# A change to a kernel

A Trainium2 kernel in raw Bass. Each change is traced through the code before it is run; then its result is given, and at the end why.

## The inputs

From the reference program:

~~~python
D_MODEL = 1024
BATCH = 1
SEQ = 256
DEPTH = 2
N_MIXERS = 2
HEAD_DIM = 64
MEM_LEN = 256
MEM_HEADS = 4
MIX_HEADS = D_MODEL // HEAD_DIM - MEM_HEADS
SWA_Q_HEADS = MIX_HEADS
SWA_KV_HEADS = MIX_HEADS // 4
WINDOW = 128
BLOCK = 128
DIFF_HEADS = MIX_HEADS // 2
DIFF_V_DIM = 2 * HEAD_DIM
N_EXPERTS = 64
TOP_K = 8
N_GROUPS = 8
TOPK_GROUPS = 4
EXPERT_HIDDEN = D_MODEL // 4
SHARED_HIDDEN = D_MODEL // 4
ROUTED_SCALE = 2.5
MOE_BLOCK = 256
DN_ALPHA = (2.0 * DEPTH) ** 0.25
DN_BETA = (8.0 * DEPTH) ** -0.25
LN_EPS = 1e-5
NEG = -1e30
kernel_name = 'hybrid_swa_sink_diffattn_memxattn_moe_deepnorm'
_drawn_inputs = setup_inputs
def setup_inputs(seed: int = 0) -> dict:
    key = jax.random.key(seed)
    ks = jax.random.split(key, 24)
    D = D_MODEL
    n_a = (DEPTH + 1) // 2
    n_b = DEPTH // 2
    sd = D ** -0.5
    nrm = lambda k, shape, scale: jax.random.normal(k, shape, jnp.float32) * scale
    qa, kva = SWA_Q_HEADS * HEAD_DIM, SWA_KV_HEADS * HEAD_DIM
    qb, vb = DIFF_HEADS * 2 * HEAD_DIM, DIFF_HEADS * DIFF_V_DIM
    mq = MEM_HEADS * HEAD_DIM
    w_in_a = jnp.concatenate([nrm(ks[0], (n_a, D, qa + kva), sd),
                              nrm(ks[1], (n_a, D, kva), sd * DN_BETA),
                              nrm(ks[2], (n_a, D, mq), sd)], axis=-1)
    w_in_b = jnp.concatenate([nrm(ks[3], (n_b, D, 2 * qb), sd),
                              nrm(ks[4], (n_b, D, vb), sd * DN_BETA),
                              nrm(ks[5], (n_b, D, mq), sd)], axis=-1)
    w_mem_kv = jnp.concatenate([nrm(ks[6], (DEPTH, D, mq), sd),
                                nrm(ks[7], (DEPTH, D, mq), sd * DN_BETA)], axis=-1)
    return {
        'x': nrm(ks[8], (BATCH, SEQ, D), 1.0),
        'mem': nrm(ks[9], (BATCH, MEM_LEN, D), 1.0),
        'w_in_a': w_in_a,
        'sinks': nrm(ks[10], (n_a, SWA_Q_HEADS), 0.5),
        'w_in_b': w_in_b,
        'lambda_qk': nrm(ks[11], (n_b, 4, HEAD_DIM), 0.1),
        'subln_g': 1.0 + nrm(ks[12], (n_b, DIFF_V_DIM), 0.02),
        'w_mem_kv': w_mem_kv,
        'w_out': nrm(ks[13], (DEPTH, D, D), sd * DN_BETA),
        'ln_g': 1.0 + nrm(ks[14], (DEPTH, 2, D), 0.02),
        'ln_b': nrm(ks[15], (DEPTH, 2, D), 0.02),
        'w_router': nrm(ks[16], (DEPTH, D, N_EXPERTS), sd),
        'router_bias': nrm(ks[17], (DEPTH, N_EXPERTS), 0.01),
        'w_gate': nrm(ks[18], (DEPTH, N_EXPERTS, D, EXPERT_HIDDEN), sd),
        'w_up': nrm(ks[19], (DEPTH, N_EXPERTS, D, EXPERT_HIDDEN), sd),
        'w_down': nrm(ks[20], (DEPTH, N_EXPERTS, EXPERT_HIDDEN, D), EXPERT_HIDDEN ** -0.5 * DN_BETA),
        'w_shared_gate': nrm(ks[21], (DEPTH, D, SHARED_HIDDEN), sd),
        'w_shared_up': nrm(ks[22], (DEPTH, D, SHARED_HIDDEN), sd),
        'w_shared_down': nrm(ks[23], (DEPTH, SHARED_HIDDEN, D), SHARED_HIDDEN ** -0.5 * DN_BETA),
    }
def setup_inputs(seed=0):
    import zlib
    import numpy as np
    out = dict(_drawn_inputs(seed))
    spreads = {}
    factors = {'sinks': 2.99, 'subln_g': 3.894}
    for name, (base, spread) in spreads.items():
        noise = np.random.default_rng([zlib.crc32(name.encode()), seed]).standard_normal(out[name].shape)
        drawn = base * np.exp(spread * noise) if base else spread * noise
        out[name] = __import__('jax').numpy.asarray(drawn.astype(out[name].dtype))
    for name, factor in factors.items():
        out[name] = (out[name] * factor).astype(out[name].dtype)
    return out
~~~

## The kernel

This version passes the check below. Parts that the changes do not touch are left out, as marked.

~~~python
import math
from contextlib import ExitStack
import numpy as np
import concourse.bass as bass
from concourse import mybir
F32 = mybir.dt.float32
BF16 = mybir.dt.bfloat16
F32R = mybir.dt.float32r
I32 = mybir.dt.int32
ALU = mybir.AluOpType
ACT = mybir.ActivationFunctionType
AX_X = mybir.AxisListType.X
P = 128
D = 1024
# ... lines 15 to 19 left out
MIX_HEADS = D // HD - MEM_HEADS
KV_HEADS = MIX_HEADS // 4
DIFF_HEADS = MIX_HEADS // 2
NE = 64
NGROUP = 8
PER_GROUP = NE // NGROUP
TOPK_GROUPS = 4
HID = D // 4
# ... lines 28 to 33 left out
KT = D // P
TT = SEQ // P
FT = HID // P
SLOTS = 64
TILE_SLOTS = SLOTS // TT
NO_SLOT = 1.0e6
RING = 4
SLOT_F32 = 3 * KT * HID
PAIRS = NE // 2
UNROLL = RING // 2
STEPS = PAIRS // UNROLL
OCTET = 8
OCT_PAIRS = OCTET // 2
OCTETS = NE // OCTET
RES_PAIR = 16
RES_STEP = RES_PAIR // UNROLL
RES_OCTET = RES_PAIR // OCT_PAIRS
# ... lines 51 to 64 left out
def build_trunk(nc, x_in, mem_in, w_in_a, sinks, w_in_b, lambda_qk, subln_g, w_mem_kv, w_out, ln_g, ln_b,
# ... lines 66 to 71 left out
        [("mem", 2 * pair + h, n, 0) for pair in range(MEM_HEADS // 2) for n in range(TT) for h in range(2)]
        + [("self", h, n, c) for h in range(DIFF_HEADS) for n in range(TT) for c in range(2)],
    ]
    def keys_of(job):
        return MEM if job[0] == "mem" else (job[2] + 1) * P
    def has_product(layer, job):
        return layer == 0 or job[0] == "mem" or job[3] == 1
    products = [[j for j, job in enumerate(jobs[l]) if has_product(l, job)] for l in range(DEPTH)]
    plan = [
# ... lines 81 to 93 stand in the diff
        for name, who, where in plan[l]:
            G[l, name] = len(readers)
            readers += who
            bank_no += where
    slot_table = [
        [("in1", 0), ("in0", 1), ("memkv", 2), ("out0", 3), ("shared", 1), ("out1", 0)],
        [("memkv", 2), ("in1", 3), ("in0", 0), ("in3", 2), ("in2", 1), ("out0", 2), ("out1", 1), ("shared", 0)],
    ]
    first_experts = [(0, 1, 2, 3), (1, 0, 3, 2)]
    downs_behind = [{"out0": (0, 1), "shared": (3,), "out1": (2,)}, {"in2": (0,), "out1": (3,), "shared": (2,)}]
# ... lines 104 to 112 left out
    assert NE % RING == 0
    with ExitStack() as ctx:
        def sb(name, shape, dt=F32):
            return ctx.enter_context(nc.sbuf_tensor(name, shape, dt))
        named = {}
        def sem(name):
            if name not in named:
                named[name] = ctx.enter_context(nc.semaphore(name))
            return named[name]
        ring = sb("ring", [P, RING, SLOT_F32])
        home = sb("home", [P, 2, KT * HID])
        x = sb("x", [P, TT, D])
        xT = sb("xT", [P, KT, SEQ])
        memT = sb("memT", [P, KT, MEM])
        acc = sb("acc", [P, TT, D])
        lnrow = sb("lnrow", [P, 2, D])
        work_at = nc.sbuf_base
        work = sb("work", [P, 9216])
        xhalf_at = nc.sbuf_base
        xhalf = sb("xhalf", [P, 2, TT, D], F32R)
        def over(name, shape, at, dt=F32):
            return nc.alloc_sbuf_tensor_at(name, shape, dt, offset=at)
        qT = work[:, 0:1536].rearrange("p (t n) -> p t n", n=SEQ)
        kT = work[:, 1536:3072].rearrange("p (t n) -> p t n", n=SEQ)
        v = work[:, 3072:4608].rearrange("p (t n) -> p t n", n=768)
        qmT = work[:, 4608:5120].rearrange("p (t n) -> p t n", n=SEQ)
        kmT = work[:, 5120:5632].rearrange("p (t n) -> p t n", n=MEM)
        vm = work[:, 5632:6144].rearrange("p (t n) -> p t n", n=MEM_HEADS * HD)
        mixT = work[:, 6144:8192].rearrange("p (t n) -> p t n", n=SEQ)
        heads = over("heads", [P, TT, 768], xhalf_at + 8192)
        memnat = over("memnat", [P, TT, D], xhalf_at + 8192)
        xg = work[:, 0:4096].rearrange("p (k s) -> p k s", k=KT)
        hidrow = work[:, 4096:4352]
        hT = [work[:, c:c + 256].rearrange("p (f s) -> p f s", f=FT) for c in (4352, 8960)]
        sg = work[:, 4608:4864]
        yhalf = over("yhalf", [P, 2, D], work_at + 4 * 5120, F32R)
# ... lines 149 to 157 stand in the diff
        prob = [scratch[:, 1028 + i * 257:1028 + (i + 1) * 257] for i in range(3)] + [work[:, 8192:8449]]
        soft = [over(f"soft{i}", [P, 256], xhalf_at + 1024 * i) for i in range(3)] + [work[:, 8450:8706]]
        softT = [over(f"softT{i}", [P, 2, P], xhalf_at + 4096 + 1024 * i) for i in range(2)]
        negmax = sb("negmax", [P, 32])
        rowsum = sb("rowsum", [P, 32])
        rden = sb("rden", [P, 32])
        ident = sb("ident", [P, P])
        ident_bf = sb("ident_bf", [P, P], BF16)
        ones = sb("ones", [P, P], BF16)
        zeros = sb("zeros", [P, 512], BF16)
        before = sb("before", [P, P], BF16)
# ... lines 169 to 174 left out
        biasrow = sb("biasrow", [P, DEPTH, NE])
        lamrow = sb("lamrow", [P, 4, HD])
        sublnrow = sb("sublnrow", [P, 2 * HD])
        lamv = sb("lamv", [P, 8])
        lamp = sb("lamp", [P, 2, HD])
        eps = sb("eps", [P, 1])
        stats = sb("stats", [P, TT, 2, 6])
        mv = sb("mv", [P, TT, 2])
        std = sb("std", [P, TT, 1])
        rstd = sb("rstd", [P, TT, 1])
        hsq, hstd, hrstd = (lamrow[:, i, 0:12] for i in range(3))
# ... lines 186 to 194 stand in the diff
        cmp2 = sb("cmp2", [P, TT, NGROUP, NGROUP])
        grank = sb("grank", [P, TT, NGROUP])
        gmask = sb("gmask", [P, TT, NGROUP])
# ... lines 198 to 204 stand in the diff
        slot_parts = sb("slot_parts", [P, 2 * TT, 3])
        gsum = sb("gsum", [P, TT])
        grec = sb("grec", [P, TT])
        rank = sb("rank", [P, TT, NE])
        cmax = sb("cmax", [P, 1])
        more = sb("more", [P, 3])
        nround = sb("nround", [P, 1])
        nround_i = sb("nround_i", [P, DEPTH], I32)
        banks = [ctx.enter_context(nc.psum_tensor(f"bank{i}", [P, 512], F32)) for i in range(8)]
        yb = banks[0:2]
# ... lines 215 to 224 stand in the diff
            return w.rearrange("(p f) n -> p f n", f=FT)
        def item_loads(it):
            l, name = it
            s = ring[:, slot_of[it], :]
            if name == "memkv" and l == 1:
                view = item_view(it, 512)
                return [(view[:, :, c:c + 256], by_row_run(w_mem_kv[l])[:, :, c:c + 256]) for c in (0, 256)]
            if name == "memkv":
                return [(s[:, 0:KT * 512].rearrange("p (k n) -> p k n", k=KT), by_row_run(w_mem_kv[l]))]
            if name == "shared":
# ... lines 235 to 249 left out
        def expert_loads(s, g, u, dn):
            n = KT * HID
            return [(s[:, 0:n].rearrange("p (k n) -> p k n", k=KT), by_row_run(g)),
                    (s[:, n:2 * n].rearrange("p (k n) -> p k n", k=KT), by_row_run(u)),
                    (s[:, 2 * n:3 * n].rearrange("p (f n) -> p f n", f=FT), by_row_pair(dn))]
        def item_view(it, n):
            return ring[:, slot_of[it], 0:KT * n].rearrange("p (k n) -> p k n", k=KT)
        def expert_view(slot):
            n = KT * HID
            s = ring[:, slot, :]
            return (s[:, 0:2 * n].rearrange("p (j k f) -> p k j f", j=2, k=KT),
                    s[:, 2 * n:3 * n].rearrange("p (f n) -> p f n", f=FT))
        def last_group(it):
            l, name = it
            return G[l, {"memkv": "vm", "in0": "q2" if l == 0 else "q5", "in1": "qm" if l == 0 else "k5", "in2": "vd", "in3": "qm",
                         "out0": "y2", "out1": "y3"}[name]]
        def resident_view(part, e):
            if part == 2:
                return x[:] if e == 0 else memT[:].rearrange("p (f j) n -> p f (j n)", f=FT)
            if part == 0:
                return home[:, e, :].rearrange("p (k n) -> p k n", k=KT)
            if e == 0:
                return lnrow[:].rearrange("p i (k n) -> p (i k) n", n=HID)
# ... lines 273 to 275 left out
        def used(sp, it):
            if it[1] == "shared":
# ... lines 278 to 285 left out
        def evacuated(eng, g):
            eng.wait_ge(sem("read_by_" + readers[g]), readers[:g + 1].count(readers[g]))
        def bank_free(pe, g):
            earlier = [o for o in range(g) if bank_no[o] == bank_no[g]]
            if earlier:
                evacuated(pe, earlier[-1])
# ... lines 292 to 295 left out
        def bank_at(g):
            return banks[bank_no[g]]
        def score_bank(s):
            return banks[4 + s % 2]
# ... lines 300 to 308 left out
        def _(sp):
# ... lines 310 to 330 left out
            def reload_down(l, units, i, b, kept=False):
                sp.wait_ge(sem(f"down_done_{l}"), 2 * units)
                for e in range(2):
                    if kept and kept_down(l, e):
                        sp.sem_inc(sem(f"down_landed{2 * b + e}_{l}"), 16)
# ... lines 336 to 346 left out
            def reload_gate(l, units, i, b, kept=False):
                sp.wait_ge(sem(f"gated_{l}"), units)
                for k in (2 * b, 2 * b + 1):
                    if kept:
                        sp.sem_inc(sem(f"gate_landed{k}_{l}"), 16)
                    else:
                        expert(l, i, k, 0)
            def reload_up(l, units, i, b, kept=False):
                sp.wait_ge(sem(f"hidden_{l}"), units)
                for k in (2 * b, 2 * b + 1):
                    if kept:
                        sp.sem_inc(sem(f"up_landed{k}_{l}"), 16)
# ... lines 359 to 366 left out
            rows = [(lamrow[:], lambda_qk[0].rearrange("(o a) b -> o a b", o=1).broadcast_to([P, 4, HD])),
                    (sublnrow[:], subln_g.broadcast_to([P, 2 * HD])),
                    (biasrow[:], router_bias.rearrange("(o a) b -> o a b", o=1).broadcast_to([P, DEPTH, NE]))]
            rows += [(wr[:, l], by_row_run(w_router[l])) for l in range(DEPTH)]
            assert len(rows) == ROWS
            def load_norm(n, extra):
                sp.wait_ge(sem(f"hidden_{n // 2}"), extra * PAIRS + (RES_PAIR + 1))
                for i, w in enumerate((ln_g, ln_b)):
                    sp.dma_start(lnrow[:, i, :], w[n // 2, n % 2:n % 2 + 1, :].broadcast_to([P, D])).then_inc(sem(f"lnrow{n}"), 16)
            extra = None
            for l in range(DEPTH):
                for k, it in enumerate(pre[l]):
                    if previous[it] is not None:
                        used(sp, previous[it])
                    elif l > 0:
                        last_user = (slot_of[it] - expert_slot0[l - 1]) % RING
                        sp.wait_ge(sem(f"down_done_{l - 1}"), extra * NE + (NE - RING + 2 * (last_user // 2) + 2))
                    load(it)
                    if l == 0 and k == RING - 1:
                        for dst, src in rows:
                            sp.dma_start(dst, src).then_inc(sem("rows"), 16)
                        for i, w in enumerate((ln_g, ln_b)):
                            sp.dma_start(lnrow[:, i, :], w[0, 0:1, :].broadcast_to([P, D])).then_inc(sem("lnrow0"), 16)
# ... lines 390 to 394 left out
                for n, k in enumerate(first_experts[l]):
# ... lines 396 to 402 left out
                    if n == 2:
# ... lines 404 to 408 left out
                        filled(sp, G[l, "xr1"] + 1)
# ... lines 410 to 417 left out
                with sp.Fori(1, RES_STEP - 1) as i:
# ... lines 419 to 426 left out
                with sp.Fori(RES_STEP, STEPS - 2) as i:
# ... lines 428 to 438 left out
                with sp.If(extra > 0):
                    with sp.Fori(0, extra) as r:
# ... lines 441 to 443 left out
                        for e in range(2):
                            sp.sem_inc(sem(f"down_rest{e}_{l}"), 16)
                        reload(l, before + 2, 0, 1)
                        reload_down(l, before + 1, 0, 0)
                        with sp.Fori(1, RES_STEP) as i:
# ... lines 449 to 456 left out
                        with sp.Fori(RES_STEP + 1, STEPS) as i:
# ... lines 458 to 465 left out
            for t in range(TT - 1):
                sp.wait_ge(sem("normed"), 2 * TT * DEPTH - TT + t + 1)
                store(t, slice(0, D))
            sp.wait_ge(sem("half_normed"), 1)
            store(TT - 1, slice(0, D // 2))
            sp.wait_ge(sem("normed"), 2 * TT * DEPTH)
            store(TT - 1, slice(D // 2, D))
            sp.wait_ge(sem("out"), 16 * (TT + 1))
        @block.gpsimd
        def _(pool):
# ... lines 476 to 482 left out
            step(pool.memset(ident[:], 0.0))
            step(pool.affine_select(out=ident[:], in_=ident[:], compare_op=ALU.not_equal, fill=1.0, base=0,
                                    pattern=[[-1, P]], channel_multiplier=1))
            step(pool.tensor_copy(ident_bf[:], ident[:]))
# ... lines 487 to 553 left out
        def _(pe):
            pe.wait_ge(sem("const"), IDENT)
            def turn_rows(src, g, t, half):
                bank_free(pe, g)
                for k in range(4):
                    last = pe.transpose(bank_at(g)[:, k * P:(k + 1) * P], src[:, t, 4 * half + k:D:KT], ident[:])
# ... lines 560 to 572 left out
            for l in range(DEPTH):
                def tiles(name, w, c0, moving, first, last, n=2):
                    g = G[l, name]
                    if first == 0:
                        bank_free(pe, g)
                    for u in range(first, last):
# ... lines 579 to 583 left out
                def memory_keys(first, last):
                    tiles("km", item_view((l, "memkv"), 512), 0, memT, first, last)
                def memory_values(first, last):
                    g = G[l, "vm"]
                    if first == 0:
                        bank_free(pe, g)
                    for u in range(first, last):
# ... lines 591 to 617 left out
                if l == 0:
# ... lines 619 to 622 left out
                    for n in range(4):
                        evacuated(pe, G[l, "x"] + n)
# ... lines 625 to 639 left out
                    for name in ("k0", "k1", "v", "q0"):
                        evacuated(pe, G[0, name])
                else:
# ... lines 643 to 649 left out
                    for n in range(4):
                        evacuated(pe, G[1, "x"] + n)
# ... lines 652 to 656 left out
                    for name in ("km", "vm", "qm"):
                        evacuated(pe, G[1, name])
                def filler_0(i):
# ... lines 660 to 681 left out
                    elif i == 8:
                        landed(pe, (0, "memkv"))
                        for n in range(4):
                            evacuated(pe, G[0, "mem"] + n)
# ... lines 686 to 766 left out
                def scores(pair):
                    if l == 0 and pair[0] in (8, 16):
                        evacuated(pe, G[0, "q1" if pair[0] == 8 else "q2"])
                    elif l == 0 and pair[0] == 24:
                        evacuated(pe, G[0, "qm"])
                        evacuated(pe, G[0, "km"])
                    elif l == 1 and pair[0] in (8, 16, 24, 28):
                        tile = {8: "0", 16: "1", 24: "4", 28: "5"}[pair[0]]
                        evacuated(pe, G[1, "k" + tile])
                        evacuated(pe, G[1, "q" + tile])
# ... lines 777 to 789 left out
                def turn(j):
# ... lines 791 to 796 left out
                    for t in range(keys_of(jobs[l][j]) // P):
                        last = pe.transpose(banks[6 + m % 2][:, t * P:(t + 1) * P], soft[s % NBUF][:, t * P:(t + 1) * P], ident[:])
                    last.then_inc(sem("turning"), 1)
                def values(pair):
                    if l == 0 and pair[0] == 24:
                        evacuated(pe, G[0, "vm"])
                    elif l == 1 and pair[0] in (8, 10, 20, 22):
                        evacuated(pe, G[1, {8: "va", 10: "vb", 20: "vc", 22: "vd"}[pair[0]]])
# ... lines 805 to 810 left out
                    for t in range(nt):
                        for i, j in enumerate(pair):
                            kind, h, n, c = jobs[l][j]
                            bank, probs = banks[2 + (m0 + i) % 2], softT[(m0 + i) % 2][:, t, :]
# ... lines 815 to 843 left out
                else:
                    g = G[l, "heads"]
                    def turn_heads(n):
                        bank_free(pe, g + n)
                        for c in range(4):
                            h, t = (4 * n + c) // 2, c % 2
                            pe.wait_ge(sem("heads_normed"), 4 * n + c + 1)
                            last = pe.transpose(bank_at(g + n)[:, c * P:(c + 1) * P], heads[:, t, h * P:(h + 1) * P], ident[:])
# ... lines 852 to 856 left out
                    for n in range(2):
                        evacuated(pe, g + n)
# ... lines 859 to 862 left out
                    evacuated(pe, g + 2)
# ... lines 864 to 869 left out
                it = (l, "shared")
                wgu = expert_view(slot_of[it])[0]
                def shared_part(t, j, ks=range(KT)):
                    for k in ks:
                        last = pe.matmul(shared_gu[t][j], xT[:, k, t * P:(t + 1) * P], wgu[:, k, j, :],
                                         start=(k == 0), stop=(k == KT - 1))
                    return last
                def logits(t):
# ... lines 878 to 893 stand in the diff
                def open_sum(n):
                    pe.matmul(sums[n][:], zeros[:, 0:P], zeros[:], start=True, stop=False)
                bank_free(pe, G[l, "logit"])
                if l == 0:
# ... lines 898 to 907 stand in the diff
                shared_part(1, 0).then_inc(sem(f"shared_gated_{l}"), 1)
                shared_part(1, 1, range(2))
                pe.wait_ge(sem("const"), CONSTS)
                pe.wait_ge(sem("chosen"), l + 1)
                g = G[l, "rank"]
                bank_free(pe, g)
                bank = bank_at(g)
                both = chosen[:].rearrange("p t e -> p (t e)")
# ... lines 916 to 930 stand in the diff
                    return sem(f"{name}_{l}")
                def chunk_out(O, c):
                    pe.wait_ge(s_(("xg_act", "xg_dve")[c % 2]), 4 * O + c // 2 + 2)
                def gather(O, backs, bank_of_chunk=gather_bank):
                    pe.wait_ge(s_("hot8_ready"), O + 1)
                    for k in range(KT):
# ... lines 937 to 944 stand in the diff
                            pe.wait_ge(s_("back_ready"), backs + 1)
                            pe.wait_ge(s_("gcol_ready"), backs + 1)
                        for t in range(TT):
                            last = product(banks[bank_of_chunk[k]][:, t * 256:(t + 1) * 256],
                                           [(xhalf[:, part, t, k * P:(k + 1) * P], hot8[:, t, :]) for part in range(2)])
                        last.then_inc(s_("gathered"), 1)
                def turn_back(U, e, b):
                    pe.wait_ge(s_("hot_ready"), U + 1)
# ... lines 953 to 955 left out
                    product(banks[1][:, 128:140], [(hots, gparts[:, :, bass.ds(e, 2), :].rearrange("p t e i -> p t (e i)"))])
                    pe.transpose(banks[1][:, 0:64].bitcast(BF16), hots, ident_bf[:]).then_inc(s_("hot_used"), 1)
                def slots_of(e, t=None):
                    first, n = (e * SLOTS, SLOTS) if t is None else (e * SLOTS + t * TILE_SLOTS, TILE_SLOTS)
                    return slice(first, first + n)
                def rows_of(t, e=None):
                    first, n = (t * 2 * TILE_SLOTS, 2 * TILE_SLOTS) if e is None else ((2 * t + e) * TILE_SLOTS, TILE_SLOTS)
                    return slice(first, first + n)
                def gate(U, O, j, rs, kept, first):
# ... lines 965 to 972 left out
                    for k in range(KT):
                        if j == 0 and k == 0 and first:
# ... lines 975 to 977 left out
                        for e in range(2):
                            last = pe.matmul(gate_bank[slots_of(e), 0:HID], xg[:, k, slots_of(2 * j + e)], w[e][:, k, :],
                                             start=(k == 0), stop=(k == KT - 1))
                    last.then_inc(s_("gated"), 1)
                def up(U, j, rs, kept):
# ... lines 983 to 991 left out
                    for k in range(KT):
                        for e in range(2):
                            last = pe.matmul(up_bank[slots_of(e), 0:HID], xg[:, k, slots_of(2 * j + e)], w[e][:, k, :],
                                             start=(k == 0), stop=(k == KT - 1))
                    last.then_inc(s_("hidden"), 1)
                def turn_h(U):
                    pe.wait_ge(s_("h_ready"), U + 1)
                    for f in range(FT):
                        last = pe.transpose(hT_bank[:, f * P:(f + 1) * P], hidrow[:, f:HID:FT], ident[:])
                    last.then_inc(s_("h_turned"), 1)
                def down(U, b, rs, gathers, turned, kept, rest=None):
# ... lines 1003 to 1011 left out
                    for half in range(2):
                        if half == 0:
                            pe.wait_ge(s_("xg_act"), 4 * gathers + 1)
                        else:
                            if rest is not None:
# ... lines 1017 to 1021 left out
                        for f in range(FT):
                            for t in range(TT):
                                for e in range(2):
                                    last = pe.matmul(yb[half][rows_of(t, e), :], hT[b][:, f, slots_of(e, t)],
                                                     w[e][:, f, half * 512:half * 512 + 512], start=(f == 0), stop=(f == FT - 1))
# ... lines 1027 to 1030 left out
                            last = pe.matmul(sums[2 * t + half][:], back[b][rows_of(t), :],
                                             yhalf[rows_of(t), n, half * 512:half * 512 + 512], start=False, stop=False)
                    return last
                def scatter(U, b):
                    pe.wait_ge(s_("y_parted"), 2 * U + 2)
                    for half in range(2):
                        scatter_half(half, b)
                def unit(r, o, j, place=2, last=False, kept=False, kept_before=False, shared=None):
                    O = r * OCTETS + o
# ... lines 1040 to 1045 stand in the diff
                        down(U - 1, 1 - b, 2 * O + (j - 1) // 2, O + 1, U + 1, False)
                        up(U, j, rs, kept)
                        scatter(U - 1, j - 1)
                        turn_h(U)
                        down(U, b, rs, O + 1, U + 1, False, rest=r)
                        return
                    up(U, j, rs, kept)
                    if place > 1:
# ... lines 1054 to 1061 stand in the diff
                    if place > 0:
                        down(U - 1, 1 - b, 2 * O + (j - 1) // 2, O + 1 + ahead, U + 2, kept_before)
                pe.wait_ge(sem("xlo"), TT * (l + 1))
                with pe.Fori(0, rounds) as r:
                    gather(r * OCTETS, None, first_gather_bank)
                    chunk_out(r * OCTETS, 5)
                    pe.wait_ge(s_("gates_set"), 1)
                    turn_back(r * PAIRS, 0, 0)
                    for j in range(OCT_PAIRS):
                        unit(r, 0, j, place=j)
                    with pe.Fori(1, RES_OCTET) as o:
                        for j in range(OCT_PAIRS):
                            unit(r, o, j)
                    for j in range(OCT_PAIRS):
                        unit(r, RES_OCTET, j, shared=j, kept=(j == 0), kept_before=(j == 1))
                    with pe.Fori(RES_OCTET + 1, OCTETS - 1) as o:
                        for j in range(OCT_PAIRS):
                            unit(r, o, j)
                    for j in range(OCT_PAIRS):
                        unit(r, OCTETS - 1, j, last=(j == OCT_PAIRS - 1))
                    for half in range(2):
                        pe.wait_ge(s_("y_parted"), r * (2 * PAIRS) + (2 * PAIRS - 1 + half))
                        scatter_half(half, OCT_PAIRS - 1)
# ... lines 1085 to 1100 left out
        def _(act):
            read = sem("read_by_A")
            def load_norm(n):
                for i, w in enumerate((ln_g, ln_b)):
                    act.dma_start(lnrow[:, i, :], w[n // 2, n % 2:n % 2 + 1, :].broadcast_to([P, D]))\
# ... lines 1106 to 1109 left out
            def copy(dst, src):
                return act.activation(dst, src, ACT.Copy)
# ... lines 1112 to 1117 left out
            for l in range(DEPTH):
# ... lines 1119 to 1169 left out
                def turned(j):
# ... lines 1171 to 1177 left out
                    copy(softT[m % 2][:, 0:nt, :], banks[6 + m % 2][:, 0:nt * P].rearrange("p (t n) -> p t n", n=P))\
                        .then_inc(sem("turned"), 1)
                def head_out(j):
# ... lines 1181 to 1185 left out
                    bank = banks[2 + m % 2]
# ... lines 1187 to 1220 left out
                norm_std(2 * l, 0)
                x_high(0)
                turned_x(0, 0)
                turned_x(0, 1)
                norm_std(2 * l, 1)
                x_high(1)
                g = G[l, "logit"]
                filled(act, g)
                act.activation(rsc[:], bank_of(g, TT, NE), ACT.Exp, scale=-1.0).then_inc(read, 1)
# ... lines 1230 to 1239 stand in the diff
                    act.wait_ge(s_("gated"), U + 1)
                    act.activation(sg, gate_bank[:, 0:HID], ACT.Silu).then_inc(s_("silu"), 1)
                def hT_out(U, b):
                    act.wait_ge(s_("h_turned"), U + 1)
                    copy(hT[b], hT_bank.rearrange("p (f s) -> p f s", f=FT)).then_inc(s_("hT_ready"), 1)
                def y_out(U, j):
                    act.wait_ge(s_("gcol_ready"), U + 2)
                    for half in range(2):
                        act.wait_ge(s_("down_done"), 2 * U + half + 1)
                        act.activation(yhalf[:, 0, half * 512:half * 512 + 512], yb[half][:], ACT.Copy, scale=gcol[:, j:j + 1])\
                           .then_inc(s_("y_first"), 1)
                def gathered(O, bank_of_chunk=gather_bank):
                    for k in range(0, KT, 2):
                        act.wait_ge(s_("gathered"), KT * O + k + 2)
                        copy(by_expert(xg[:, k, :]), by_tile(banks[bank_of_chunk[k]])).then_inc(s_("xg_act"), 1)
# ... lines 1255 to 1261 stand in the diff
                    if last:
                        y_out(U - 1, (j - 1) % OCT_PAIRS)
                        hT_out(U, j % 2)
                        y_out(U, j)
# ... lines 1266 to 1271 stand in the diff
                        y_out(U - 1, (j - 1) % OCT_PAIRS)
# ... lines 1273 to 1278 stand in the diff
                    gathered(r * OCTETS, first_gather_bank)
# ... lines 1280 to 1286 stand in the diff
                        unit(r, OCTETS - 1, j, last=(j == OCT_PAIRS - 1))
                act.wait_ge(sem("x_summed"), l + 1)
                act.activation(passed, x[:, 1, :], ACT.Copy, scale=-1.0 / D, accum_out=mv[:, 1, 0:1]).then_inc(sem("mean_less"), 1)
                norm_std(2 * l + 1, 0)
                act.wait_ge(sem("mean_less"), l + 1)
                act.activation(passed, x[:, 1, :], ACT.Square, bias=mv[:, 1, 0:1], accum_out=mv[:, 1, 1:2]).then_inc(sem("stats"), 1)
                act.wait_ge(sem("stats"), TT * (2 * l + 1) + 2)
                act.activation(std[:, 1, :], mv[:, 1, 1:2], ACT.Sqrt, scale=1.0 / D, bias=eps[:]).then_inc(sem("std"), 1)
# ... lines 1295 to 1298 left out
        def _(dve):
# ... lines 1300 to 1306 left out
            def copy(dst, src):
                return dve.tensor_copy(dst, src)
# ... lines 1309 to 1312 left out
            def norm(n, src, t, less=False):
# ... lines 1314 to 1322 left out
                for i in range(parts):
                    cols = slice(i * D // parts, (i + 1) * D // parts)
# ... lines 1325 to 1329 left out
            for l in range(DEPTH):
# ... lines 1331 to 1433 left out
                for n in range(4):
# ... lines 1435 to 1440 left out
                    evacuated(dve, g)
# ... lines 1442 to 1449 left out
                for n in range(2):
                    g = G[l, "xr1"] + n
# ... lines 1452 to 1454 left out
                dve.sem_inc(sem(f"shared_rest_{l}"), 1)
                dve.sem_inc(sem(f"gcol_ready_{l}"), 1)
                dve.sem_inc(sem(f"xg_dve_{l}"), 1)
                dve.sem_inc(sem(f"hot_used_{l}"), 2)
                dve.sem_inc(sem(f"gathered_{l}"), 1)
                if l == 0:
                    dve.wait_ge(sem("rows"), ROWS * 16)
                evacuated(dve, G[l, "logit"])
                link(dve.tensor_scalar(aff[:], rsc[:], 1.0, None, ALU.add))
                link(dve.reciprocal(aff[:], aff[:]))
                link(dve.tensor_tensor(sel[:], aff[:], biasrow[:, l:l + 1, :].broadcast_to([P, TT, NE]), ALU.add))
                for t in range(TT):
                    for n in range(NGROUP):
                        last = dve.max(top2[:, t, n, :], sel[:, t, n * PER_GROUP:(n + 1) * PER_GROUP])
# ... lines 1469 to 1482 left out
                grouped = sel[:].rearrange("p t (g e) -> p t g e", g=NGROUP)
                link(dve.tensor_tensor(grouped, grouped, to_members(gmask[:]), ALU.mult))
                link(dve.tensor_tensor(grouped, grouped, to_members(goff[:]), ALU.add))
                for t in range(TT):
                    last = dve.max(top8[:, t, :], sel[:, t, :])
                link(last)
                for t in range(TT):
                    last = dve.match_replace(rsc[:, t, :], top8[:, t, :], sel[:, t, :], -2.0 * BIG)
                link(last)
                dve.tensor_tensor(chosen[:], rsc[:], sel[:], ALU.not_equal).then_inc(sem("chosen"), 1)
                def shared_hidden(t):
                    dve.wait_ge(sem(f"shared_silu_{l}"), t + 1)
                    dve.wait_ge(sem(f"shared_gu_{l}"), t + 1)
                    dve.tensor_tensor(hsrow[:, t, :], sgs[:, t, :], shared_gu[t][1], ALU.mult)\
                       .then_inc(sem(f"shared_h_{l}"), 1)
                def s_(name):
                    return sem(f"{name}_{l}")
                def equal(dst, slots, e, n, r):
# ... lines 1501 to 1503 left out
                    ranks = rank[:, :, bass.ds(e, n)].rearrange("p t (e o) -> p t e o", o=1).broadcast_to(shape)
# ... lines 1505 to 1513 left out
                g = G[l, "rank"]
                filled(dve, g)
                link(dve.scalar_tensor_tensor(out=rank[:], in0=bank_of(g, TT, NE), scalar=1.0, in1=chosen[:], op0=ALU.add, op1=ALU.mult))
                one_hot8(0, 0, 0)
                link(dve.tensor_reduce(cmax[:], bank_at(g)[:, TT * NE:2 * TT * NE], AX_X, ALU.max))
# ... lines 1519 to 1521 left out
                evacuated(dve, g)
# ... lines 1523 to 1526 left out
                link(dve.tensor_tensor(gate[:], aff[:], chosen[:], ALU.mult))
                link(dve.tensor_reduce(gsum[:], gate[:], AX_X, ALU.add))
                link(dve.reciprocal(grec[:], gsum[:]))
                for t in range(TT):
                    last = dve.tensor_scalar(gate[:, t, :], gate[:, t, :], grec[:, t:t + 1], ROUTED_SCALE, ALU.mult, ALU.mult)
                link(last)
                gp = [gparts[:, :, :, i] for i in range(3)]
                link(copy(gp[0], gate[:]))
                link(dve.tensor_tensor(gate[:], gate[:], gp[0], ALU.subtract))
                link(copy(gp[1], gate[:]))
                dve.tensor_tensor(gp[2], gate[:], gp[1], ALU.subtract).then_inc(s_("gates_set"), 1)
                dve.wait_ge(sem(f"routed_{l}"), 1)
                rounds = dve.value_load(nround_i[0:1, l:l + 1], min_val=0, max_val=3) + 1
                def gathered(O, bank_of_chunk=gather_bank):
                    for k in range(1, KT, 2):
                        dve.wait_ge(s_("gathered"), KT * O + k + 2)
                        copy(by_expert(xg[:, k, :]), by_tile(banks[bank_of_chunk[k]])).then_inc(s_("xg_dve"), 1)
                def slot_gates(U, j):
                    dve.wait_ge(s_("back_ready"), U + 2)
                    dve.scalar_tensor_tensor(out=slot_parts[:].rearrange("p b i -> p (b i)"), in0=banks[1][:, 128:140], scalar=1.0,
                                             in1=own_block[:].rearrange("p b i -> p (b i)"), op0=ALU.mult, op1=ALU.mult,
                                             accum_out=gcol[:, j:j + 1]).then_inc(s_("gcol_ready"), 1)
                def hidden(U):
                    dve.wait_ge(s_("silu"), U + 1)
                    dve.wait_ge(s_("hidden"), U + 1)
                    dve.tensor_tensor(hidrow, sg, up_bank[:, 0:HID], ALU.mult).then_inc(s_("h_ready"), 1)
# ... lines 1553 to 1555 left out
                        part = slice(half * 512, half * 512 + 512)
                        dve.wait_ge(s_("y_first"), 2 * U + half + 1)
                        dve.scalar_tensor_tensor(out=yhalf[:, 1, part], in0=yb[half][:], scalar=gcol[:, j:j + 1],
                                                 in1=yhalf[:, 0, part].bitcast(F32), op0=ALU.mult, op1=ALU.subtract)\
                           .then_inc(s_("y_parted"), 1)
                def unit(r, o, j, first=False, last=False):
                    O = r * OCTETS + o
                    U = O * OCT_PAIRS + j
                    b = j % 2
# ... lines 1565 to 1571 stand in the diff
                        y_out(U, j)
                        return
                    one_hot(U + 1, OCTET * o + 2 * j + 2, 1 - b, r)
                    hidden(U)
                    slot_gates(U + 1, (j + 1) % OCT_PAIRS)
                    if j == 0 and not last_octet:
                        one_hot8(O + 1, OCTET * o + OCTET, r)
                    if j == OCT_PAIRS - 1:
                        gathered(O + 1)
                    if not first:
                        y_out(U - 1, (j - 1) % OCT_PAIRS)
                with dve.Fori(0, rounds) as r:
                    last_octet = False
                    gathered(r * OCTETS, first_gather_bank)
                    slot_gates(r * PAIRS, 0)
                    for j in range(OCT_PAIRS):
                        unit(r, 0, j, first=(j == 0))
                    with dve.Fori(1, OCTETS - 1) as o:
                        for j in range(OCT_PAIRS):
                            unit(r, o, j)
                    last_octet = True
                    for j in range(OCT_PAIRS):
                        unit(r, OCTETS - 1, j, last=(j == OCT_PAIRS - 1))
# ... lines 1595 to 1610 left out
def kernel(**inputs):
# ... lines 1612 to 1619 left out
    out = nc.dram_tensor("out_x", (1, SEQ, D), F32, kind="ExternalOutput").ap()
# ... lines 1621 to 1623 left out
~~~

## The check

Each version is built for the chip and then run in the instruction-level simulator with its race detector on. The run must end, and the outputs must be finite and agree with the reference within bounds. A version can fail by a data race, a semaphore race, a deadlock, NaN or inf, wrong values, a read of memory that it has not written, or a refusal by the build. The simulator fills memory that was never written with NaN and refuses most reads of bytes that still belong to an earlier tile.

## Change 1, to the kernel above

~~~diff
--- before.py
+++ after.py
@@ -81,13 +81,13 @@
         [("x", "DADA", (0, 1, 2, 3)), ("k0", "A", (0,)), ("k1", "D", (1,)), ("v", "D", (2,)), ("q0", "A", (3,)),
          ("q1", "D", (0,)), ("q2", "A", (1,)), ("mem", "DADA", (0, 1, 0, 1)), ("qm", "A", (0,)), ("km", "D", (1,)), ("vm", "A", (0,)),
          ("y0", "D", (1,)), ("y1", "D", (0,)), ("y2", "D", (4,)), ("xr0", "AA", (2, 3)), ("y3", "D", (5,)),
-         ("xr1", "DD", (0, 1)), ("logit", "A", (2,)), ("rank", "D", (3,))],
+         ("xr1", "DD", (0, 1)), ("logit", "A", (2,)), ("rank", "D", (2,))],
         [("km", "D", (0,)), ("x", "DADA", (2, 3, 4, 5)), ("vm", "A", (1,)), ("k0", "D", (0,)), ("qm", "A", (2,)),
          ("q0", "A", (1,)), ("k1", "D", (0,)), ("va", "A", (1,)), ("vb", "D", (0,)), ("q1", "A", (1,)),
          ("k4", "D", (0,)), ("q4", "A", (1,)), ("vc", "D", (0,)), ("vd", "A", (1,)), ("k5", "D", (0,)), ("q5", "A", (1,)),
          ("heads", "DAD", (2, 6, 3)),
          ("y0", "D", (0,)), ("y1", "D", (1,)), ("y2", "D", (4,)), ("xr0", "AA", (2, 3)), ("y3", "D", (5,)),
-         ("xr1", "DD", (0, 1)), ("logit", "A", (2,)), ("rank", "D", (3,))],
+         ("xr1", "DD", (0, 1)), ("logit", "A", (2,)), ("rank", "D", (2,))],
     ]
     G, readers, bank_no = {}, "", []
     for l in range(DEPTH):
@@ -149,9 +149,8 @@
         hot8 = over("hot8", [P, TT, OCTET * TILE_SLOTS], work_at + 4 * 7168, F32R)
         back = [over(f"back{i}", [P, P], work_at + 4 * (8192 + P * i), F32R) for i in range(OCT_PAIRS)]
         hot_tile = [over(f"hot_tile{i}", [P, TT, 2 * TILE_SLOTS], work_at + 4 * (8704 + 64 * i), BF16) for i in range(2)]
-        hsT = work[:, 7680:8192].rearrange("p (f n) -> p f n", f=FT)
         sgs = work[:, 5120:5632].rearrange("p (t n) -> p t n", t=TT)
-        hsrow = work[:, 5632:6144].rearrange("p (t n) -> p t n", t=TT)
+        hsrow = work[:, 7680:8192].rearrange("p (t n) -> p t n", t=TT)
         shared_wd = acc[:]
         scratch = acc[:].rearrange("p t n -> p (t n)")
         score = [scratch[:, i * 257:(i + 1) * 257] for i in range(NBUF)]
@@ -186,9 +185,9 @@
         square = work[:, 8706:8834]
         passed = work[:, 5120:6144]
         wr = sb("wr", [P, DEPTH, KT, NE])
-        rsc = sb("rsc", [P, TT, NE])
-        aff = sb("aff", [P, TT, NE])
-        sel = sb("sel", [P, TT, NE])
+        route = sb("route", [P, 4, TT, NE])
+        rsc, aff, sel, gate = (route[:, i] for i in range(4))
+        hsT = route[:].rearrange("p (f i) t e -> p f (i t e)", f=FT)
         top2 = sb("top2", [P, TT, NGROUP, 8])
         gsc = sb("gsc", [P, TT, NGROUP])
         cmp1 = sb("cmp1", [P, TT, NGROUP, NGROUP])
@@ -198,7 +197,6 @@
         goff = sb("goff", [P, TT, NGROUP])
         top8 = sb("top8", [P, TT, 8])
         chosen = sb("chosen", [P, TT, NE], BF16)
-        gate = sb("gate", [P, TT, NE])
         gparts = sb("gparts", [P, TT, NE, 3], BF16)
         gcol = sb("gcol", [P, OCT_PAIRS])
         own_block = sb("own_block", [P, 2 * TT, 3])
@@ -215,10 +213,10 @@
         sums = banks[4:8]
         up_bank, gate_bank = banks[2], banks[3]
         gather_bank = (0, 1, 2, 0, 1, 2, 0, 2)
-        first_gather_bank = (0, 1, 2, 3, 0, 1, 2, 0)
+        first_gather_bank = (0, 2, 1, 3, 0, 1, 2, 0)
         hT_bank = up_bank[:, HID:HID + FT * P]
-        shared_gu = ((banks[4][:, 0:HID], banks[4][:, HID:2 * HID]), (banks[6][:, 0:HID], banks[2][:, 0:HID]))
-        shared_hT = (banks[5], banks[1])
+        shared_gu = ((banks[3][:, 0:HID], banks[3][:, HID:2 * HID]), (banks[0][:, 0:HID], banks[1][:, 0:HID]))
+        shared_hT = gate_bank[:, HID:HID + FT * P]
         def by_row_run(w):
             return w.rearrange("(p k) n -> p k n", k=KT)
         def by_row_pair(w):
@@ -878,16 +876,17 @@
                     for n in range(2):
                         evacuated(pe, G[l, f"xr{t}"] + n)
                     return product(bank_at(G[l, "logit"])[:, t * NE:(t + 1) * NE], rows(xT, t, wr[:, l], 0, NE))
-                def shared_turn(t):
-                    pe.wait_ge(sem(f"shared_h_{l}"), t + 1)
+                def shared_turn(t, r):
+                    pe.wait_ge(sem(f"shared_h_{l}"), TT)
+                    pe.wait_ge(sem(f"shared_rest_{l}"), r + 1)
+                    pe.wait_ge(sem(f"shared_hT_{l}"), r * TT + (t + 1))
                     for f in range(FT):
-                        last = pe.transpose(shared_hT[t][:, f * P:(f + 1) * P], hsrow[:, t, f:HID:FT], ident[:])
+                        last = pe.transpose(shared_hT[:, f * P:(f + 1) * P], hsrow[:, t, f:HID:FT], ident[:])
                     last.then_inc(sem(f"shared_turned_{l}"), 1)
                 def shared_down(q, r):
                     t, half = q // 2, q % 2
                     pe.wait_ge(sem(f"shared_wd_landed_{l}"), 16)
-                    pe.wait_ge(sem(f"shared_hT_{l}"), t + 1)
-                    pe.wait_ge(sem(f"shared_rest_{l}"), r + 1)
+                    pe.wait_ge(sem(f"shared_hT_{l}"), r * TT + (t + 2))
                     for f in range(FT):
                         pe.matmul(sums[q][:], hsT[:, f, t * P:(t + 1) * P], shared_wd[:, f, half * 512:half * 512 + 512],
                                   start=False, stop=False)
@@ -898,10 +897,15 @@
                     pe.wait_ge(sem("rows"), ROWS * 16)
                 logits(0)
                 landed(pe, it)
+                shared_part(0, 0, range(KT - 2))
                 evacuated(pe, G[l, "y2"])
-                shared_part(0, 0, range(KT - 2))
+                open_sum(0)
+                open_sum(2)
                 turn_x(l, "xr1", 4 * l, 1, 0)
                 shared_part(0, 0, range(KT - 2, KT))
+                evacuated(pe, G[l, "y3"])
+                open_sum(1)
+                open_sum(3)
                 logits(1).then_inc(sem("group"), 1)
                 shared_part(0, 1).then_inc(sem(f"shared_gu_{l}"), 1)
                 evacuated(pe, G[l, "logit"])
@@ -916,15 +920,6 @@
                 product(bank[:, 0:TT * NE], [(before[:], both)])
                 product(bank[:, TT * NE:2 * TT * NE], [(ones[:], both)]).then_inc(sem("group"), 1)
                 shared_part(1, 1, range(2, KT)).then_inc(sem(f"shared_gu_{l}"), 1)
-                open_sum(3)
-                shared_turn(0)
-                pe.wait_ge(sem(f"shared_h_{l}"), 1)
-                open_sum(0)
-                shared_turn(1)
-                pe.wait_ge(sem(f"shared_silu_{l}"), 2)
-                open_sum(2)
-                pe.wait_ge(sem(f"shared_hT_{l}"), 1)
-                open_sum(1)
                 pe.wait_ge(sem(f"routed_{l}"), 1)
                 rounds = pe.value_load(nround_i[0:1, l:l + 1], min_val=0, max_val=3) + 1
                 def s_(name):
@@ -937,8 +932,10 @@
                         earlier = [c for c in range(k) if bank_of_chunk[c] == bank_of_chunk[k]]
                         if earlier:
                             chunk_out(O, earlier[-1])
-                        if k == 1:
-                            pe.wait_ge(sem(f"shared_hT_{l}"), TT)
+                        if backs is None and k == 0:
+                            pe.wait_ge(sem(f"shared_silu_{l}"), TT)
+                        if backs is None and k == 2:
+                            pe.wait_ge(sem(f"shared_h_{l}"), TT)
                         if k == 2 and backs is not None:
                             pe.wait_ge(s_("hT_ready"), backs)
                         if k == 1 and backs is not None:
@@ -1040,6 +1037,8 @@
                     U = O * OCT_PAIRS + j
                     b = j % 2
                     rs = 2 * O + j // 2
+                    if shared in (1, 2):
+                        pe.wait_ge(sem(f"shared_hT_{l}"), r * TT + (shared + 1))
                     gate(U, O, j, rs, kept, place == 0)
                     if last:
                         scatter(U - 2, j - 2)
@@ -1054,8 +1053,10 @@
                         scatter(U - 2, (j - 2) % OCT_PAIRS)
                     turn_back(U + 1, OCTET * o + 2 * j + 2, 1 - b)
                     turn_h(U)
-                    if shared is not None:
-                        shared_down(shared, r)
+                    if shared in (0, 1):
+                        shared_turn(shared, r)
+                    for q in ((), (0,), (1, 2), (3,))[shared or 0]:
+                        shared_down(q, r)
                     ahead = j == OCT_PAIRS - 1
                     if ahead:
                         gather(O + 1, U + 2)
@@ -1230,10 +1231,9 @@
                 for t in range(TT):
                     act.wait_ge(sem((f"shared_gu_{l}", f"shared_gated_{l}")[t]), 1)
                     act.activation(sgs[:, t, :], shared_gu[t][0], ACT.Silu).then_inc(sem(f"shared_silu_{l}"), 1)
-                for t in range(TT):
-                    act.wait_ge(sem(f"shared_turned_{l}"), t + 1)
-                    copy(hsT[:, :, t * P:(t + 1) * P], shared_hT[t][:, 0:FT * P].rearrange("p (f s) -> p f s", f=FT))\
-                        .then_inc(sem(f"shared_hT_{l}"), 1)
+                def shared_out(t, r):
+                    act.wait_ge(sem(f"shared_turned_{l}"), r * TT + (t + 1))
+                    copy(hsT[:, :, t * P:(t + 1) * P], shared_hT.rearrange("p (f s) -> p f s", f=FT)).then_inc(sem(f"shared_hT_{l}"), 1)
                 def s_(name):
                     return sem(f"{name}_{l}")
                 def silu(U):
@@ -1255,7 +1255,7 @@
                 def back_out(U, b):
                     act.wait_ge(s_("hot_used"), U + 3)
                     copy(back[b][:], banks[1][:, 0:64].bitcast(BF16)).then_inc(s_("back_ready"), 1)
-                def unit(r, o, j, first=False, last=False):
+                def unit(r, o, j, first=False, last=False, shared=None):
                     O = r * OCTETS + o
                     U = O * OCT_PAIRS + j
                     silu(U)
@@ -1266,6 +1266,8 @@
                         return
                     back_out(U + 1, (j + 1) % OCT_PAIRS)
                     hT_out(U, j % 2)
+                    if shared in (0, 1):
+                        shared_out(shared, r)
                     if j == OCT_PAIRS - 1:
                         gathered(O + 1)
                     if not first:
@@ -1273,6 +1275,7 @@
                 act.sem_inc(s_("xg_act"), 1)
                 act.sem_inc(s_("back_ready"), 1)
                 act.sem_inc(s_("hT_ready"), 1)
+                act.sem_inc(s_("shared_hT"), 1)
                 act.wait_ge(s_("routed"), 1)
                 rounds = act.value_load(nround_i[0:1, l:l + 1], min_val=0, max_val=3) + 1
                 with act.Fori(0, rounds) as r:
@@ -1280,7 +1283,12 @@
                     back_out(r * PAIRS, 0)
                     for j in range(OCT_PAIRS):
                         unit(r, 0, j, first=(j == 0))
-                    with act.Fori(1, OCTETS - 1) as o:
+                    with act.Fori(1, RES_OCTET) as o:
+                        for j in range(OCT_PAIRS):
+                            unit(r, o, j)
+                    for j in range(OCT_PAIRS):
+                        unit(r, RES_OCTET, j, shared=j)
+                    with act.Fori(RES_OCTET + 1, OCTETS - 1) as o:
                         for j in range(OCT_PAIRS):
                             unit(r, o, j)
                     for j in range(OCT_PAIRS):
@@ -1565,7 +1573,7 @@
                     if last:
                         y_out(U - 1, (j - 1) % OCT_PAIRS)
                         hidden(U)
-                        dve.memset(hsT, 0.0).then_inc(s_("shared_rest"), 1)
+                        dve.memset(hsrow, 0.0).then_inc(s_("shared_rest"), 1)
                         dve.tensor_scalar(slot_no[:], slot_no[:], float(TILE_SLOTS), None, ALU.add).then_inc(s_("slots_set"), 1)
                         one_hot8(O + 1, 0, r + 1)
                         one_hot(U + 1, 0, 0, r + 1)
~~~

### Trace

1. The hunks, in order.
- Plan: "rank" moves from bank 3 to bank 2 in both layers.
- Views: `hsrow` moves to `work[7680:8192]`, the old `hsT` range.
- `route` [P,4,2,64] replaces `rsc`, `aff`, `sel` and `gate`; `hsT` is a view over all of it.
- Banks: `first_gather_bank` becomes (0,2,1,3,0,1,2,0). `shared_gu[0]` goes to bank 3, `shared_gu[1]` to banks 0 and 1, and `shared_hT` to bank 3 columns 256:512.
- PE: `shared_turn(t, r)` and `shared_down` get new waits. The `open_sum` calls move before the `xr1` turn and before `logits(1)`, and the old turn block goes.
- PE gather: waits on `shared_silu` (k=0) and `shared_h` (k=2) replace the one on `shared_hT`.
- PE unit: an `shared_hT` wait before `gate`; turns at shared 0 and 1; downs (), (0,), (1,2), (3,).
- ACT: `shared_out(t, r)` inside octet 4, a seed of 1 on `shared_hT`, and the octet loop split.
- DVE: the end-of-round memset clears `hsrow` instead of `hsT`.

2. Rank in bank 2. The same bank held "logit". PE runs `evacuated(pe, G[l, "logit"])` and `bank_free(pe, g)` before the rank products, so ACT's Exp read is over. The next writer is gather k=1, also bank 2. PE has by then waited `routed_{l}`, which announces the round count derived from `cmax`; DVE reads `rank` and `cmax` through linked instructions first. The lines between `cmax` and `routed` are left out, but `nround_i` must follow `cmax`.

3. `shared_gu` banks. Bank 3 last held the second half of xr0. `logits(0)` waits for `xr{t}` with t=0, and `shared_part(0, 0, ...)` follows it. Banks 0 and 1 held xr1; `logits(1)` waits for both before `shared_part(1, ...)`. Does a start flag destroy an open group? The Trainium skill's PSUM page says a start clears the bits of the whole bank in the written quadrants. In bank 3 the gate group ends at k=7 before `shared_part(0, 1)` starts, and the turns and logits issued between its k=5 and k=6 use banks 0, 1 and 2, the sums 4 to 7. Nothing is lost.

4. Collisions on those banks. ACT reads bank 3 after `shared_gu` reaches 1, when both halves are finished. DVE reads the up half only after `shared_silu` >= 1. For t=1 ACT reads bank 0 while PE still fills bank 1: different banks. DVE waits `shared_gu` >= 2 before bank 1.

5. First gather, r=0. k=0 writes bank 0 after `shared_silu` >= 2. k=1 writes bank 2 (step 2). k=2 writes bank 1 after `shared_h` >= 2, and k=3 writes bank 3 under that same wait. k=4 waits for chunk 0: `xg_act` >= 2 (seed 1 plus one copy). k=5 on bank 1 waits for chunk 2: `xg_act` >= 3. k=6 on bank 2 waits for chunk 1: `xg_dve` >= 2. k=7 waits for chunk 4: `xg_act` >= 4. Each count is met. `chunk_out(..., 5)` still covers bank 1 for `turn_back`, and implies chunk 3 has left bank 3, since DVE handles 1, 3, 5 in order.

6. First gather, r=1. Bank 2 at k=1 held the last up product and `hT_bank`. The last `down` needed that hT, which ACT copied out, and `h_ready` came from DVE's read. The final scatter waits `y_parted` = 64 for banks 0 and 1. All are free.

7. `hsrow` bytes 7680:8192. `hot8` is 7168:7680 (2*8*32 = 512 words) and `back` starts at 8192, so neither overlaps. `mixT` covers 6144:8192, but its PE readers end with y3, which DVE evacuates before `shared_hidden`. The memset at round end comes after `hidden(U)` of unit 31, whose PE product follows octet 4's transposes. The next round waits `shared_rest` >= r+1, so round 1 turns zeros and adds nothing.

8. `hsT` over `route`. Grouping (f i) with f=2 puts rsc and aff in f=0, sel and gate in f=1, each 2*2*64 = 256 words: shape [P,2,256], as the turn needs. ACT writes it in octet 4. The last printed use of `gate` is the subtraction that increments `gates_set`, awaited by PE before octet 0. In layer 1 ACT's Exp follows PE's logits, hence layer 0's downs. The byte total is unchanged: four 512-byte rows.

9. Octet 4, r=0. PE j=0: gate, up, turn_h, then `shared_turn(0)` wants `shared_hT` >= 1 (the seed). Could ACT still be reading bank 3's gate half? `h_ready` was awaited in `turn_h`, and DVE's `hidden` awaited `silu`; closed. ACT copies: `shared_hT` = 2. PE j=1 wants 2 before `gate`, `shared_turn(1)` wants 2, `shared_down(0)` wants 2. ACT copies: 3. PE j=2 wants 3; downs 1 and 2 want 2 and 3; j=3's down wants 3. At r=1 each threshold rises by 2, as does the count. `shared_down(0)` may overlap ACT's second copy, but columns 0:128 and 128:256 of each f are disjoint.

10. A cycle? ACT unit 0 waits for the turn after `hT_out`; PE issues that turn before `down(U-1)`, so ACT's later `y_out(U-1)` is not needed for it. ACT's split loops cover 1 to 3, 4, 5 and 6, then 7, matching PE. No cycle appears.

11. Sums opened early. `open_sum(0)` on bank 4 follows the wait for y2, and `open_sum(1)` on bank 5 the wait for y3. Banks 6 and 7 held softmax turns, whose copies feed the value products, and the heads turn in bank 6 is evacuated. y3 does not depend on work after its wait, since tile 1's normalization needs it before xr1.

12. The operand `zeros`. The old calls followed `pe.wait_ge(sem("const"), CONSTS)`; the new ones precede it, with only `IDENT` awaited in the printed PE lines. Is the memset of `zeros` ordered in layer 0? PE reaches this point after ACT used `eps` in `norm_std(0, 0)` and DVE normalized, and x's turns feed `logits(0)`; an ACT or DVE wait on the later constants would order `zeros` transitively. The pool memset order and those waits are left out. The suspicion stays open, without a printed line that proves a race.

13. Weighing. Banks, counts, views and rounds all agree. The riskiest new access is `open_sum` reading `zeros` ahead of the CONSTS wait, which would be a data race if neither the pool order nor a transitive wait covers it. The riskiest one with printed lines is the turn into bank 3 beside the gate half, closed by `pe.wait_ge(s_("h_ready"), U + 1)` and the new `shared_hT` wait before `gate`. The forecast is a pass, with a data race next.

Verdict before the run: it passes the check (chance of passing: 73 in 100).

### Result

The version passed the check. It also gave the right result on a Trainium2 chip.

## Why change 1 passed

A near version failed with a data race:

~~~text
PsumBankConflict: PSUM bank conflict (core 0): PE WRITE(bank3) and the earlier Activation READ(bank3) both use PSUM bank 3, partitions 0-31, and nothing orders them: the earlier instruction is Activation instruction #223 and engine PE is only synchronized with Activation instructions through #221.
Prior Instruction I-7755 : ACT Activation wait:S[shared_turned_0]>=R[Activation_tmp_7752] out=[dt.float32@route_set:[[512, 128], [256, 2], [1, 128]]] in=[dt.float32@bank3_set+256:[[512, 128], [1, 256]], 0, 1, 0] func=ActivationFunctionType.Copy  update:S[shared_hT_0]++1
[cut]
~~~

From that version to this one:

~~~diff
--- before.py
+++ after.py
@@ -1038,4 +1038,6 @@
                     b = j % 2
                     rs = 2 * O + j // 2
+                    if shared in (1, 2):
+                        pe.wait_ge(sem(f"shared_hT_{l}"), r * TT + (shared + 1))
                     gate(U, O, j, rs, kept, place == 0)
                     if last:
~~~

The tightest place is bank 3 in octet 4. `shared_hT = gate_bank[:, HID:HID + FT * P]` puts the turned shared rows in columns 256:512 of the bank whose columns 0:256 receive every gate product. After `shared_turn(0, r)`, ACT's `shared_out` reads those columns, and PE's next `gate` writes the same bank.

`shared_turned` orders only turn before copy. The reverse needs `pe.wait_ge(sem(f"shared_hT_{l}"), r * TT + (shared + 1))` ahead of `gate`. With ACT's seed of 1, the first copy makes 2 and the second 3, which are the thresholds for shared = 1 and 2 at r = 0. Each later round adds 2 to both sides.

The near version lacks just that wait. Its message names the ACT Copy #223, which waits on `shared_turned_0`, reads `bank3_set+256`, writes `route_set` without an offset and increments `shared_hT_0`. That is `shared_out(0, r)`. PE was synchronized only through #221. The PE instruction's id is cut; it is likely the `gate` of shared = 1. The wait in `shared_down(0, r)` comes after that gate, too late.

The deciding rule is in the message and in the Trainium skill's PSUM page: two engines conflict on a bank and quadrant even at disjoint columns.

The trace in hindsight. The forecast was right. Step 9 decided it with the `shared_hT` counts, which recount correctly; step 13 names the wait. Step 9 asked only whether the turn could meet a read of the gate half; the reverse pair, ACT's copy against the next gate, was never spelled out.

Step 3 is false in "the turns and logits issued between its k=5 and k=6 use banks 0, 1 and 2, the sums 4 to 7". Only `open_sum(0)`, `open_sum(2)` and one `turn_x` call for xr1 stand there, so the sums are banks 4 and 6; `logits(1)` follows k=7. Step 7 calls 7680:8192 bytes; they are fp32 columns of `work`, and its comparison of ranges holds in those units.

Steps 2, 11 and 12 rested partly on left-out lines. The pass settles step 12's doubt about `zeros` for the checker.

To carry over. When a second tenant moves into unused columns of a PSUM bank that another product rewrites, check both directions: its write against the old reader, and its reader against the next write to the other columns.
